# A change to a kernel

A Trainium2 kernel in raw Bass. Each change is traced through the code before it is run; then its result is given, and at the end why.

## The inputs

From the reference program:

~~~python
D_MODEL = 1024
BATCH = 1
SEQ = 1024
DEPTH = 2
DEC_BATCH = 8
DEC_SEQ = 1
PAST_LEN = 4096
PAGE_SIZE = 128
HEAD_DIM = 64
ROT_DIM = HEAD_DIM // 4
ROPE_THETA = 500000.0
DILATED_GROUPS = ((128, 1), (512, 4), (2048, 16))
N_GROUPS_A = len(DILATED_GROUPS)
N_HEADS_A = D_MODEL // HEAD_DIM
N_HEADS_B = D_MODEL // HEAD_DIM
N_KV_HEADS_B = 2
GQA_B = N_HEADS_B // N_KV_HEADS_B
WINDOW_B = 128
BLOCK_B = 128
D_FF = 2816
CONV_W = 3
N_MIXERS = 2
N_LAYERS_A = (DEPTH + 1) // 2
N_LAYERS_B = DEPTH // 2
ALPHA = (2.0 * DEPTH) ** 0.25
BETA = (8.0 * DEPTH) ** -0.25
LN_EPS = 1e-5
NEG_INF = -1e30
SCALE = 1.0 / math.sqrt(HEAD_DIM)
kernel_name = "hybrid_dilated_swa_sink_convffn_step"
~~~

The reference program's inputs, by name, type and shape:

~~~text
x_prompt: float32 [1, 1024, 1024]
x_sample: float32 [8, 1, 1024]
cache_a1: float32 [1, 8, 2, 128, 16, 64]
cache_a2: float32 [1, 8, 2, 512, 16, 64]
cache_a3: float32 [1, 8, 2, 2048, 16, 64]
cache_b: float32 [1, 8, 2, 128, 2, 64]
state_ffn: float32 [2, 8, 2, 2816]
w_qkv_a: float32 [1, 1024, 9216]
w_o_a: float32 [1, 1024, 1024]
w_qkv_b: float32 [1, 1024, 1280]
b_qkv_b: float32 [1, 1280]
sinks_b: float32 [1, 16]
w_o_b: float32 [1, 1024, 1024]
b_o_b: float32 [1, 1024]
w_up: float32 [2, 1024, 5632]
conv_w: float32 [2, 3, 2816]
conv_b: float32 [2, 2816]
w_down: float32 [2, 2816, 1024]
ln_g: float32 [2, 2, 1024]
ln_b: float32 [2, 2, 1024]
~~~

## The kernel

This version passes the check below. Parts that the changes do not touch are left out, as marked.

~~~python
import math
from contextlib import ExitStack
import numpy as np
import concourse.bass as bass
from concourse import mybir
F32 = mybir.dt.float32
F32R = mybir.dt.float32r
ALU = mybir.AluOpType
ACT = mybir.ActivationFunctionType
AX_X = mybir.AxisListType.X
P = 128
D = 1024
SEQ = 1024
NS = 8
T = SEQ + NS
PAST = 4096
HD = 64
# ... lines 18 to 21 left out
NG = len(GROUPS)
# ... lines 23 to 31 left out
KT = D // P
PAIRS = NH // 2
QT = SEQ // P
# ... lines 35 to 37 left out
CW = 352
KEYS = 128
def f32(ap):
    return ap.bitcast(F32)
def need(eng, sem, count):
    if isinstance(count, int) and count <= 0:
        return
    eng.wait_ge(sem, count)
# ... lines 46 to 55 left out
def take(ap, i):
    if isinstance(i, int):
        return ap[i]
    flat = ap[bass.ds(i, 1)]
# ... lines 60 to 63 left out
    pe.matmul(out, w_hi, x_hi, start=first, stop=False)
    pe.matmul(out, w_hi, x_lo, start=False, stop=False)
    return pe.matmul(out, w_lo, x_hi, start=False, stop=last)
# ... lines 67 to 91 left out
def pair_tokens(ap, g, s):
    if g == 0:
        return ap[:, 2 * P * s:2 * P * (s + 1)].rearrange("p (i q) -> p i q", i=2)
    if g == 1:
        return class_major(ap, g)[:, s, :].rearrange("p (i q) -> p i q", i=2)
# ... lines 97 to 103 stand in the diff
        def sb(name, shape, dt=F32):
            return ctx.enter_context(nc.sbuf_tensor("a_" + name, shape, dt))
        def ps(name):
# ... lines 107 to 114 stand in the diff
        mask = sb("mask", [P, 2 * P])
        mask3 = sb("mask3", [P, P])
        ident = sb("ident", [P, P])
        ev = sb("ev", [P, 2, CW])
        rot = sb("rot", [P, CW])
# ... lines 120 to 126 stand in the diff
        sr = sb("sr", [16, 2, NG, P])
        mt = sb("mt", [16, P])
# ... lines 129 to 135 left out
        with ExitStack() as lent:
            def sb_lent(name, shape, dt=F32R):
                return lent.enter_context(nc.sbuf_tensor("a_" + name, shape, dt))
            w_hi = sb_lent("w_hi", [P, 2, KT, P])
            w_lo = sb_lent("w_lo", [P, 2, KT, P])
# ... lines 141 to 151 left out
        s_const, s_xhi, s_xlo, s_sel, s_zero = (sem(x) for x in ("const", "xhi", "xlo", "selr", "zero"))
        x_in = [sem(f"x_in{i}") for i in range(KT)]
        w_in = [sem("w_in0"), sem("w_in1")]
        s_whi, s_wlo, s_gemm, s_evac = (sem(x) for x in ("whi", "wlo", "gemm", "evac"))
        s_shuf, s_t1, s_t2, s_qp, s_kq = (sem(x) for x in ("shuf", "t1", "t2", "qp", "kq"))
        kq_out = [sem("kq_out0"), sem("kq_out1")]
        s_vout, s_vtr, s_vev = (sem(x) for x in ("vout", "vtr", "vev"))
        s_scores, s_masked, s_probs, s_ptr, s_pt, s_pv, s_oev = (
            sem(x) for x in ("scores", "masked", "probs", "ptr", "pt", "pv", "oev"))
# ... lines 161 to 166 stand in the diff
            sem("d_" + x) for x in ("min", "exp", "step", "norm", "tr", "pts", "dn", "fin", "pn", "om", "ot"))
        k_unit = units_kv[:, 8]
        ring = [units_kv[:, k] for k in (9, 10, 11, 12)] + [raw[:, 0]]
        ring += [units_kv[:, k] for k in (0, 2, 4, 5, 1, 3, 8, 6, 7)]
        ring += [x.rearrange("p (a f) -> p a f", a=KT) for x in (
# ... lines 172 to 177 stand in the diff
        vs = flat[:, 0:192].rearrange("p (g m s) -> p g m s", g=NG, m=PAIRS)
        sel_h, sel_b, nmx, den = rot[:, 0:128], rot[:, 128:132], rot[:, 132:134], rot[:, 134:136]
        own = rot[:, 136:168].rearrange("p (m s) -> p m s", m=PAIRS)
# ... lines 181 to 188 left out
        dn = vt[:, 776:968].rearrange("p (h g m s) -> p h g m s", h=2, g=NG, m=PAIRS)
# ... lines 190 to 196 stand in the diff
        kc = KEYS + 1
        key_cols = pv_bank[:, 2 * P:4 * P].rearrange("p (h k) -> p h k", h=2)
        own_cols = gb[1][:, 0:2 * NG].rearrange("p (h g) -> p h g", h=2)
        units = [(g, b) for half in range(2) for g in range(NG) for b in range(4 * half, 4 * half + 4)]
# ... lines 201 to 206 stand in the diff
        def attends(u):
# ... lines 208 to 235 left out
        def fetch_stats(queue, q, arrived, *which):
            need(queue, s_stout, q * 16)
            for w in which:
                src = dram["st_scr"][w * 48:(w + 1) * 48, :].rearrange("(g h j) i -> g (h j i)", g=NG, h=2)
                queue.dma_start(sr[:, w, 0, :], src[0].rearrange("(r i) -> r i", i=P)).then_inc(arrived, 16)
                for h in range(2):
                    row = src[1, h * SEQ:(h + 1) * SEQ].rearrange("(c b j i) -> b j c i", c=4, b=2, i=32)
                    for b in range(2):
                        queue.dma_start(
                            sr[8 * h + 4 * b:8 * h + 4 * b + 4, w, 1, :].rearrange("j (c i) -> j c i", c=4),
                            row[b]).then_inc(arrived, 16)
                    row = src[2, h * SEQ:(h + 1) * SEQ].rearrange("(c j i) -> j c i", c=16, i=8)
                    queue.dma_start(sr[8 * h:8 * h + 8, w, 2, :].rearrange("j (c i) -> j c i", c=16),
                                   row).then_inc(arrived, 16)
# ... lines 250 to 256 stand in the diff
        def _(sp_e):
            def load_block(b):
                need(sp_e, s_wlo, b - 1)
                sp_e.dma_start(raw[:, b % 2], dram["w_a"][b].rearrange("p (k c) -> p k c", k=KT)).then_inc(w_in[b % 2], 16)
# ... lines 261 to 267 left out
            for dst, name in ((cos, "cos"), (sin, "sin"), (mask, "mask_a"), (mask3, "mask_c"), (ident, "ident")):
                sp_e.dma_start(dst[:, :], dram[name]).then_inc(s_const, 16)
# ... lines 270 to 279 left out
            def load_value(i):
# ... lines 281 to 298 left out
                    sp_e.wait_ge(s_ptr, 2 * (NU + i - 16))
# ... lines 300 to 306 stand in the diff
                if r < 3:
# ... lines 308 to 310 left out
            def body(u, i, s):
                q, g = pair_group(i)
                if attends(u):
                    roll(u)
                    if s == 0:
                        need(sp_e, s_evac, 9 * (i + 1))
                        sp_e.dma_start(dram["vT"][g][q * P:(q + 1) * P, :], vt[:, :]).then_inc(s_vout, 16)
# ... lines 318 to 340 left out
            sp_e.wait_ge(s_wlo, NB)
            sp_e.dma_start(diag, dram["diag0"]).then_inc(s_ddiag, 16)
            for k in (11, 14, 12, 13):
                load_value(k)
# ... lines 345 to 355 stand in the diff
        @block.scalar
        def _(act):
            def split_w(b):
                act.wait_ge(w_in[b % 2], 16 * (b // 2 + 1))
                need(act, s_gemm, 3 * (b - 1))
                act.copy(w_hi[:, b % 2], raw[:, b % 2]).then_inc(s_whi, 1)
            split_w(0)
            for i in range(KT):
                act.wait_ge(x_in[i], 16)
                act.copy(x_hi[:, i, :], o[:, (i % 6) // NG, i % NG, :]).then_inc(s_xhi, 1)
# ... lines 366 to 387 left out
            def evacuate_o(u):
# ... lines 389 to 394 left out
                src = pv_bank[:, 0:2 * P].rearrange("p (i q) -> p i q", i=2)
# ... lines 396 to 733 left out
        def _(pe):
# ... lines 735 to 766 left out
            def scores(u):
# ... lines 768 to 773 left out
                for j in range(2):
                    t, w0 = 2 * s + j, first_key(u, j)
                    for h in range(2):
                        rows = slice(HD * h, HD * h + HD)
# ... lines 778 to 780 left out
            def weigh_values(u):
# ... lines 782 to 786 left out
                for j in range(2):
                    need(pe, s_pt, 2 * u + j + 1)
                    b0 = first_key(u, j) // P
                    for b in range(b0, 2):
                        kt = 2 * s + j - 1 + b
                        for h in range(2):
                            c, rows = (2 * b + h) * P, slice(HD * h, HD * h + HD)
# ... lines 794 to 886 left out
            def value_four(n, x):
                half, g = divmod(n, NG)
# ... lines 889 to 901 stand in the diff
                    last.then_inc(s_val, 1)
            def spread_own():
                pe.wait_ge(s_dn, 1)
                pe.wait_ge(s_pt, 2 * NU)
                for half in range(2):
                    for g in range(NG):
                        dst = pt_bank[1][:, g * PAIRS * NS:(g + 1) * PAIRS * NS].rearrange("p (m s) -> p m s", s=NS)
                        last = pe.matmul(dst[:, :, 4 * half:4 * half + 4], sel_h, dn[:, half, g], start=True, stop=True)
                last.then_inc(s_dfin, 1)
            def gather_heads(half, part):
                pe.wait_ge(s_dom, half + 1)
                dst = pv_bank[:, 0:PAIRS * NS].rearrange("p (m s) -> p m s", s=NS)
# ... lines 914 to 938 left out
RING = 3
# ... lines 940 to 962 left out
def norm_block(stage, what, at):
# ... lines 964 to 966 left out
    if stage == 0:
        return end + 2 + at + (1 if what == "var" else 0)
    if what == "affine":
        at += 0.5
    return (26, 66)[stage - 1] + int(2 * at) if stage < NCH else end + 2 + int(2 * at)
def norm_steps(b):
    for stage in range(N_STAGES - 1):
# ... lines 974 to 993 stand in the diff
            return ctx.enter_context(nc.sbuf_tensor(f"t{layer}_" + name, shape, dt))
        def sem(name):
            return semaphore(nc, f"t{layer}_" + name, sems)
        g_bank, u_bank, z_bank, mean_bank, var_bank = banks[0:2], banks[2:4], banks[4:6], banks[6], banks[7]
        biased = layer == 1
# ... lines 999 to 1010 stand in the diff
        gtail = sb("gtail", [P, FT, 2 + NS])
        state = sb("state", [P, FT, 2, NS])
# ... lines 1013 to 1019 stand in the diff
        w_in = [sem(f"w_in{i}") for i in range(RING)]
        s_whi, s_blk = sem("whi"), sem("blk")
        s_wlo = [sem("wlo_pool"), sem("wlo_dve")]
        s_ze, s_zx, s_z, s_add, s_rows = (sem(x) for x in ("ze", "zx", "z", "add", "rows"))
        s_gev, s_hist, s_save, s_cv, s_conv, s_silu, s_mul, s_hhi, s_hlo = (
            sem(x) for x in ("gev", "hist", "save", "cv", "conv", "silu", "mul", "hhi", "hlo"))
        s_mean, s_zc, s_sq, s_red, s_var, s_sd, s_rstd, s_norm, s_xhi, s_y, s_yodd, s_ln, s_out = (
            sem(x) for x in ("mean", "zc", "sq", "red", "var", "sd", "rstd", "norm", "xhi", "y", "yodd", "lnd", "out"))
        def unit(c, m):
            return FT * c + m
        def hidden(parts, m, n):
            return parts[0][:, m, 0:n] if m < KT else parts[1][:, m - KT, 0:n]
        def prepared(parity):
# ... lines 1033 to 1038 stand in the diff
            return banks[z_index(kind, c, m) % 6] if kind == "o" else z_bank[m % 2]
        def before_in_bank(kind, c, m):
# ... lines 1041 to 1059 left out
        def stored(stage):
            return final and stage >= NCH
        def o_part(c, q):
# ... lines 1063 to 1069 stand in the diff
        def two(ap, k, n):
            return ap[:, 2 * k:2 * k + 2, 0:n]
# ... lines 1072 to 1074 left out
        def _(sp):
            def source(kind, m, j):
# ... lines 1077 to 1080 left out
                if kind == "p":
                    return dram["w_b"][AHEAD[m]]
# ... lines 1083 to 1091 stand in the diff
            def load_w(b):
                kind, c, m, j = slots[b]
                n = pieces(b) * P
# ... lines 1095 to 1109 stand in the diff
                        sp.dma_start(dst, dram[name][layer]).then_inc(s_const, 16)
                if kind == "o" and m == 5 and c + 1 < NCH:
                    for q in range(4):
                        load_o(c + 1, q)
                if stored(stage_of("d", c - 1)) and kind == "g" and m == 14:
                    store_y = c - 1
                    off, n = CHUNKS[store_y]
                    need(sp, s_y, KT * (NCH + store_y + 1))
# ... lines 1118 to 1124 stand in the diff
                sp.dma_start(views["nsink"], dram["sinks"].partition_broadcast(P)).then_inc(s_next, 16)
            need(sp, s_save, NCH * FT)
            sp.dma_start(dram["gT"][layer], gtail[:, :, :]).then_inc(s_out, 16)
            if final:
                off, n = CHUNKS[NCH - 1]
                for k in range(KT // 2):
                    need(sp, s_y, KT * (N_STAGES - 1) + k + 1)
                    need(sp, s_yodd, k + 1)
                    sp.dma_start(two(dram["yT"].rearrange("(m p) t -> p m t", p=P)[:, :, off:off + n], k, n),
                                 two(z[(N_STAGES - 1) % 2], k, n)).then_inc(s_out, 16)
            need(sp, s_out, 16 * (1 + NCH - 1 + KT // 2 if final else 1))
            if not final:
                sp.wait_ge(s_next, 16 * 6)
        @block.scalar
# ... lines 1139 to 1150 stand in the diff
                need(act, s_blk, b)
                act.activation(out_bank("o", c, m)[:, 0:n], out_bank("o", c, m)[:, 0:n], ACT.Identity,
# ... lines 1153 to 1157 left out
            def high_h(c, m):
                n = CHUNKS[c][1]
                act.wait_ge(s_mul, unit(c, m) + 1)
                act.copy(hidden(h_hi, m, n), acc[:, unit(c, m) % 3, 0:n]).then_inc(s_hhi, 1)
# ... lines 1162 to 1235 left out
                norm(N_STAGES - 1, what, k)
# ... lines 1237 to 1243 stand in the diff
                pool.wait_ge(s_whi, b + 1 - ready)
                pool.tensor_tensor(w_lo[:, b % RING, cols], raw[:, b % RING, cols],
                                   f32(w_hi[:, b % RING, cols]), ALU.subtract).then_inc(s_wlo[0], 1)
# ... lines 1247 to 1258 left out
            def low_h(c, m):
                n = CHUNKS[c][1]
                pool.wait_ge(s_hhi, unit(c, m) + 1)
                pool.tensor_tensor(hidden(h_lo, m, n), acc[:, unit(c, m) % 3, 0:n], f32(hidden(h_hi, m, n)),
                                   ALU.subtract).then_inc(s_hlo, 1)
            def norm(stage, what, k):
                n, zp, part = CHUNKS[stage % NCH][1], stage % 2, stage // NCH
                if what == "affine" and stored(stage) and stage == N_STAGES - 1:
                    m = 2 * k + 1
                    pool.wait_ge(s_norm, 4 * stage + k + 1)
                    pool.tensor_scalar(z[zp][:, m, 0:n], z[zp][:, m, 0:n], ln[:, part, 0, m:m + 1],
                                       ln[:, part, 1, m:m + 1], ALU.mult, ALU.add).then_inc(s_yodd, 1)
                if what == "affine" and not stored(stage):
                    for m in (2 * k, 2 * k + 1):
# ... lines 1273 to 1280 stand in the diff
                    low_h(c, m - 2)
                if kind == "d" and m == 0 and j == 0:
                    low_h(c, FT - 2)
                if b % 2 == 0 and ready <= b + 2 < N_BLOCKS:
                    split(b + 2)
# ... lines 1286 to 1289 left out
                if kind == "g":
                    if c == 0 and m == 0:
                        pool.wait_ge(s_set, 1)
# ... lines 1293 to 1315 left out
        def _(dve):
            def split(b):
# ... lines 1318 to 1324 stand in the diff
                dve.tensor_tensor(lo, src, f32(hi), ALU.subtract).then_inc(s_olo, 1)
            def residual(kind, c, m):
                zi, (off, n) = z_index(kind, c, m), CHUNKS[c]
                stage = stage_of(kind, c)
                dst = z[stage % 2][:, m, 0:n]
# ... lines 1330 to 1349 left out
            def convolve(c, m):
# ... lines 1351 to 1357 left out
                if c == NCH - 1:
                    ins = dve.scalar_tensor_tensor(out=acc[:, unit(c, m) % 3, k:n], in0=gbuf[:, mp, 2 + k:2 + n], scalar=tap(m, 2),
                                                   in1=state[:, m, 0, :], op0=ALU.mult, op1=ALU.add)
                chain(c, m, 0, ins)
                ins = dve.scalar_tensor_tensor(out=a, in0=gbuf[:, mp, 1:1 + k], scalar=tap(m, 1), in1=a,
# ... lines 1363 to 1414 left out
            def sample_rows():
                taps_of = lambda i: taps[:, :, i].unsqueeze(2).broadcast_to((P, FT, NS))
                old, new = state[:, :, 0, :], state[:, :, 1, :]
                dve.tensor_tensor(old, old, taps_of(0), ALU.mult).then_inc(s_rows, 1)
                dve.wait_ge(s_rows, 1)
                dve.tensor_tensor(old, old, taps_of(3), ALU.add)
                dve.tensor_tensor(new, new, taps_of(1), ALU.mult).then_inc(s_rows, 1)
                dve.wait_ge(s_rows, 2)
# ... lines 1423 to 1428 stand in the diff
            for b in range(n_blocks):
                kind, c, m, j = slots[b]
                if b % 2 == 1 and ready <= b + 2 < n_blocks:
                    split(b + 2)
# ... lines 1433 to 1454 left out
        def _(pe):
            def keep_busy(n):
# ... lines 1457 to 1463 stand in the diff
                if kind == "o":
                    if m == 0 and c > 0:
                        pe.wait_ge(s_olo, 4 * (c - staged) + 4)
                    need(pe, s_z, before_in_bank(kind, c, m) + 1)
                    return out_bank(kind, c, m), h_hi[c % 2][:, 0:KT, 0:n], h_lo[c % 2][:, 0:KT, 0:n]
# ... lines 1469 to 1486 left out
                return z_bank[m % 2], h_hi[part][:, a:a + nk, 0:n], h_lo[part][:, a:a + nk, 0:n]
            def multiply(b):
                kind, c, m, j = slots[b]
                n, nk, wp = CHUNKS[c][1], pieces(b), b % RING
                first, last_block = kind != "d" or j == 0, kind != "d" or j == 2
                need(pe, s_wlo[b % 2], lowered(b))
                out, xh, xl = operands(b)
                for kt in range(nk):
                    if b == 0 and kt % 2 == 0 and not staged:
                        pe.wait_ge(s_olo, kt // 2 + 1)
                    cols = slice(kt * P, (kt + 1) * P)
                    last = product(pe, out[:, 0:n], w_hi[:, wp, cols], w_lo[:, wp, cols], xh[:, kt], xl[:, kt],
                                   first and kt == 0, last_block and kt == nk - 1)
                last.then_inc(s_blk, 1)
            def project_ahead(b):
                i, wp = slots[b][2], b % RING
                pe.wait_ge(s_wlo[b % 2], lowered(b))
                for c in range(2):
# ... lines 1505 to 1507 left out
                    for kt in range(KT):
                        cols = slice(kt * P, (kt + 1) * P)
# ... lines 1510 to 1516 left out
            def norm(stage, what):
                n = CHUNKS[stage % NCH][1]
                if what == "mean":
                    if stage == 0:
# ... lines 1521 to 1531 stand in the diff
                multiply(b)
            for b in range(N_BLOCKS, n_blocks):
                project_ahead(b)
# ... lines 1535 to 1541 stand in the diff
        def sb(name, shape, dt=F32):
            return ctx.enter_context(nc.sbuf_tensor("b_" + name, shape, dt))
# ... lines 1544 to 1550 stand in the diff
        o_hi, o_lo = o_first
        k_hi = sb("k_hi", [P, SEQ], F32R)
        k_lo = sb("k_lo", [P, SEQ], F32R)
        q_hi = sb("q_hi", [P, 3, SEQ], F32R)
        q_lo = sb("q_lo", [P, 3, SEQ], F32R)
        v = sb("v", [P, QT, NKV_B, HD])
        ev = sb("ev", [P, 2, CW])
# ... lines 1558 to 1565 stand in the diff
        ts = sb("ts", [P, 3, 2, 2])
# ... lines 1567 to 1570 left out
        vb = raw[:, 2, :].rearrange("p (b f) -> p b f", b=NS)
# ... lines 1572 to 1579 stand in the diff
        pn, ot2 = (t2[:, a:a + PAIRS * NS].rearrange("p (m s) -> p m s", m=PAIRS) for a in (0, PAIRS * NS))
# ... lines 1581 to 1584 left out
        kd = raw[:, 0, :].rearrange("p (b k) -> p b k", b=NS)
        flat_ev = ev[:, :, :].rearrange("p a b -> p (a b)")
        om, pts = (flat_ev[:, a:a + 2 * P].rearrange("p (h c) -> p h c", h=2) for a in (0, 2 * P))
        kc = KEYS + 1
        gb = banks[6:8]
        gemm_bank = gb[0]
        s_bank, pt_bank, v_bank = banks[0:2], banks[2:4], banks[4:6]
        s_prep, s_vt = sem("prep"), sem("vt")
        w_in = [sem("w_in0"), sem("w_in1")]
        s_whi, s_wlo, s_gemm, s_evac = (sem(x) for x in ("whi", "wlo", "gemm", "evac"))
# ... lines 1595 to 1613 left out
        HELD = (0, 2, 1, 3)
# ... lines 1615 to 1656 left out
        def _(sp_e):
# ... lines 1658 to 1664 left out
            def store_o(n):
                need(sp_e, s_oev, PER * (n + 1))
                sp_e.dma_start(dram["o_scr"][n * P:(n + 1) * P, CW:SEQ], o[:, n % 2, :]
                               ).then_inc(o_out[n % 2] if n < PAIRS - 2 else s_stored, 16)
            def prepare(b):
                need(sp_e, s_wlo, NBLK - 4 if b == RING - 1 else NBLK - 3 + RING - 1 - b)
                sp_e.dma_start(raw[:, 1], dram["w_o1"][b]).then_inc(w_in[1], 16)
            load(3)
            load(4)
# ... lines 1674 to 1681 stand in the diff
                store(r)
            sp_e.wait_ge(s_vout, 16)
            sp_e.dma_start(vs[:, :], dram["vT_b"][:, SEQ:T]).then_inc(s_dvs, 16)
            def cached_keys():
                sp_e.wait_ge(s_wlo, NBLK - 3)
# ... lines 1687 to 1705 left out
        def _(act):
            def split(b):
                act.wait_ge(w_in[slot(b)], 16 * ((b - 3) // 2 + 1))
                act.wait_ge(s_gemm, b - 1 if b < 5 else 3 * (b - 3))
                act.copy(w_hi[:, slot(b)], raw[:, slot(b)]).then_inc(s_whi, 1)
# ... lines 1711 to 1714 left out
            def evacuate_v(ch):
# ... lines 1716 to 1718 left out
                src = (v_bank + gb)[ch]
                act.activation(vt[:, off:off + width], src[:, 0:width], ACT.Identity, bias=bias[:, AHEAD[V]:AHEAD[V] + 1]).then_inc(s_vt, 1)
            def evacuate(r):
                off, width, n = tokens(r)
                b = WEIGHTS[TURNS[r][0]]
                src = banks[HELD[r]] if r < 4 else gb[(r - 3) % 2]
# ... lines 1725 to 1729 left out
            def high(r):
# ... lines 1731 to 1734 left out
                elif n < width:
                    m = pair_of(r)
                    act.wait_ge(s_dz, 2)
                    for h in range(2):
                        rows = slice(HD * h, HD * h + HD)
# ... lines 1740 to 1747 left out
            def evacuate_o(s):
                n, j = divmod(s, PER)
                need(act, s_pv, 2 * s + 2)
                src, a, b = weighed(s), 2 * j * P, 2 * (j + 1) * P
# ... lines 1752 to 1818 left out
            def split(b):
                need(pool, s_whi, b - 2)
                need(pool, s_wlo, b - 3)
                pool.tensor_tensor(w_lo[:, slot(b)], raw[:, slot(b)], f32(w_hi[:, slot(b)]), ALU.subtract).then_inc(s_wlo, 1)
# ... lines 1823 to 1868 left out
        def _(dve):
            swap = [i ^ (ROT // 2) if i < ROT else i for i in range(32)]
            def split(b):
                need(dve, s_whi, b - 2)
                dve.tensor_tensor(w_lo[:, slot(b)], raw[:, slot(b)], f32(w_hi[:, slot(b)]), ALU.subtract).then_inc(s_wlo, 1)
# ... lines 1874 to 1944 left out
            def normalise():
# ... lines 1946 to 1950 left out
                for half in range(2):
                    last = dve.tensor_scalar(probs[:, half, :], probs[:, half, :], dden[:, half:half + 1], None, ALU.mult)
                last.then_inc(s_dnorm, 1)
                dve.wait_ge(s_dnorm, 1)
                for half in range(2):
                    last = dve.tensor_scalar(dn[:, half], own[:, :, :], probs[:, half, KEYS:kc], None, ALU.mult)
                last.then_inc(s_dn, 1)
# ... lines 1958 to 1964 stand in the diff
                    last = dve.tensor_reduce(om2[:, half, :], om[:, half].rearrange("p (k d) -> p d k", k=NKV_B), op=ALU.add,
# ... lines 1966 to 1971 left out
            def finish_samples():
                dve.wait_ge(s_dfin, 1)
                src = gemm_bank[:, PAIRS * NS:2 * PAIRS * NS].rearrange("p (m s) -> p m s", s=NS)
                dve.tensor_tensor(ot[:, :, :], src, ot2, ALU.add).then_inc(s_dot, 1)
# ... lines 1976 to 1997 left out
        def _(pe):
            def chunk(c):
# ... lines 2000 to 2007 left out
                for kt in range(KT):
                    cols = slice(kt * P, (kt + 1) * P)
# ... lines 2010 to 2012 left out
            def part(n, j):
                for k in range(PART * j, PART * (j + 1)):
# ... lines 2015 to 2020 left out
                    cols = slice(kt * P, (kt + 1) * P)
# ... lines 2022 to 2026 left out
            def scores(s):
# ... lines 2028 to 2032 left out
                for i in range(2):
                    t, w0 = 2 * j + i, first_key(s, i)
                    for h in range(2):
                        rows = slice(64 * h, 64 * h + 64)
# ... lines 2037 to 2084 left out
            def value_products():
                pe.wait_ge(s_dpts, 1)
                pe.wait_ge(s_dn, 1)
                for half in range(2):
                    for j in range(4):
                        rows = slice(32 * j, 32 * j + 32)
                        pe.matmul(gemm_bank[rows, 2 * P + half * P:3 * P + half * P], pts[:, half, rows], vb[:, 4 * half + j, :],
# ... lines 2092 to 2098 stand in the diff
                dst = gemm_bank[:, PAIRS * NS:2 * PAIRS * NS].rearrange("p (m s) -> p m s", s=NS)
                for half in range(2):
                    for x in range(2):
                        rows = slice(HD * x, HD * x + HD)
                        last = pe.matmul(dst[rows, :, 4 * half:4 * half + 4], om2[:, half, :], own_x[:, x], start=True, stop=True)
# ... lines 2104 to 2130 left out
def roll_pieces(dram, it):
    pieces = []
    for g, rows in ((2, 8), (1, 1), (0, 1), (3, 1)):
        src, dst = (dram["cache_b"], dram["roll_b"]) if g == 3 else (dram[f"cache{g}"], dram[f"roll{g}"])
# ... lines 2135 to 2147 left out
ROLLS = 4 * (4 * (8 + 3)) + 2
# ... lines 2149 to 2166 stand in the diff
            sp.wait_ge(s_roll, 16 * ROLLS)
def shape_constants():
    f = np.float32
    pos = np.concatenate([np.arange(SEQ), np.full(NS, PAST)]).astype(f)
# ... lines 2171 to 2174 left out
    half = ROT // 2
# ... lines 2176 to 2198 left out
    own = lambda want: ((b4[:, None, None] == seqs) & want & real[:, None, None]).astype(f)
# ... lines 2200 to 2232 left out
    for layer, w_o in enumerate((w_o_a[0], w_o_b)):
# ... lines 2234 to 2249 left out
def kernel(**inputs):
# ... lines 2251 to 2254 left out
    dram = {k: nc.dram_tensor(k, v.shape, F32, kind="ExternalInput").ap() for k, v in ins.items()}
    dram.update({k: nc.dram_tensor(k, s, F32, kind="ExternalOutput").ap() for k, s in OUTPUTS.items()})
    dram.update({k: nc.dram_tensor(k, s, F32, kind="Internal").ap() for k, s in SCRATCH.items()})
# ... lines 2258 to 2275 left out
~~~

## The check

Each version is built for the chip and then run in the instruction-level simulator with its race detector on. The run must end, and the outputs must be finite and agree with the reference within bounds. A version can fail by a data race, a semaphore race, a deadlock, NaN or inf, wrong values, a read of memory that it has not written, or a refusal by the build. The simulator fills memory that was never written with NaN and refuses most reads of bytes that still belong to an earlier tile.

## Change 1, to the kernel above

~~~diff
--- before.py
+++ after.py
@@ -97,7 +97,15 @@
     return class_major(ap, g)[:, 4 * s:4 * s + 4, :].rearrange("p (i c) q -> p i c q", i=2)
 def pair_shape(ap, g):
     return ap.rearrange("p i (c q) -> p i c q", c=2) if g == 2 else ap
-def mixer_a(nc, x_hi, x_lo, dram, s_roll):
+FIRST_AT = (T, T + CW, T + 2 * CW, T + 3 * CW, T + 4 * CW, 4 * T, 0, 3 * T)
+def first_rows(rows, p, n):
+    if n == 1:
+        return rows[:, FIRST_AT[p]:FIRST_AT[p] + CW].unsqueeze(1)
+    step = FIRST_AT[p + 1] - FIRST_AT[p]
+    return rows[:, FIRST_AT[p]:FIRST_AT[p] + 2 * step].rearrange("p (a b) -> p a b", a=2)[:, :, 0:CW]
+def samples_out(rows):
+    return rows[:, 2 * KT * CW:2 * KT * CW + PAIRS * NS].rearrange("p (m s) -> p m s", m=PAIRS)
+def mixer_a(nc, x_hi, x_lo, raw_ring, rows, dram, s_roll, s_stored):
     ctx = ExitStack()
     sems = []
     with ctx:
@@ -107,8 +115,8 @@
             return ctx.enter_context(nc.psum_tensor("a_" + name, [P, 512], F32))
         def sem(name):
             return semaphore(nc, "a_" + name, sems)
-        raw = sb("raw", [P, 2, KT, P])
-        v = sb("v", [P, QT, P])
+        raw = raw_ring[:, 0:2].rearrange("p a (k c) -> p a k c", k=KT)
+        v = raw_ring[:, 2].rearrange("p (t f) -> p t f", t=QT)
         vt = sb("vt", [P, T])
         cos = sb("cos", [P, T])
         sin = sb("sin", [P, T])
@@ -120,7 +128,7 @@
         qp = sb("qp", [P, 2, CW])
         sp = sb("sp", [P, 2, 2, 2, 2 * P])
         pt = sb("pt", [P, 2, 4 * P])
-        o = sb("o", [P, 2, NG, T])
+        o = rows[:, :].rearrange("p (a g t) -> p a g t", a=2, g=NG)
         fbm = sb("fbm", [P, NG, P])
         st = sb("st", [P, 2, 96])
         stT = sb("stT", [96, P])
@@ -161,6 +169,7 @@
         s_sttr, s_stcp, s_stout, s_srin, s_dve, s_dd, s_mw, s_f, s_fb, s_fbm, s_fbr, s_oout = (
             sem(x) for x in ("sttr", "stcp", "stout", "srin", "dve", "dd", "mw", "f", "fb", "fbm", "fbr", "oout"))
         s_rep, s_lst, s_lcp = (sem(x) for x in ("replicas", "last_stats", "last_copied"))
+        s_rows = sem("rows_in")
         s_dcon, s_dvs, s_ddiag, s_qz, s_gz, s_qbd, s_key, s_val, s_kadd, s_ownk, s_own = (
             sem("d_" + x) for x in ("con", "vs", "diag", "qz", "gz", "qbd", "key", "val", "kadd", "ownk", "own"))
         s_dmin, s_dexp, s_dstep, s_dnorm, s_dtr, s_dpts, s_dn, s_dfin, s_dpn, s_dom, s_dot = (
@@ -172,6 +181,7 @@
             sin[:, 0:D], sp[:, 0].rearrange("p b c d -> p (b c d)"), sp[:, 1].rearrange("p b c d -> p (b c d)"),
             pt[:, :, :].rearrange("p a b -> p (a b)"))] + [v[:, :, :]]
         RD = len(ring)
+        REUSED = (0, 1, 2, 3, 5)
         d_in = [sem(f"d_unit{i}") for i in range(RD)]
         s_kin = sem("d_key_in")
         flat = ev[:, :, :].rearrange("p a b -> p (a b)")
@@ -190,7 +200,8 @@
         pts = vt[:, 0:768].rearrange("p (h g r) -> p h g r", h=2, g=NG)
         flat_qp = qp[:, :, :].rearrange("p a b -> p (a b)")
         pn = flat_qp[:, 0:192].rearrange("p (g m s) -> p g m s", g=NG, m=PAIRS)
-        ot, ot2 = (flat_qp[:, a:a + 64].rearrange("p (m s) -> p m s", m=PAIRS) for a in (192, 256))
+        ot2 = flat_qp[:, 256:320].rearrange("p (m s) -> p m s", m=PAIRS)
+        ot = samples_out(rows)
         om = cos[:, 0:D]
         diag = raw[:, 1].rearrange("p a b -> p (a b)")
         v_banks = gb, s_bank
@@ -201,6 +212,8 @@
         NI = PAIRS * NG
         NB = NI * 3
         NU = NI * SUPER
+        def unit_at(i):
+            return i if i < RD else REUSED[i - RD]
         def steps(body):
             for u in range(-SUPER, NU + 2):
                 body(u, u // SUPER, u % SUPER)
@@ -250,7 +263,8 @@
         def store_merged(queue, p, tiles=slice(0, QT)):
             cols = slice(tiles.start * P, tiles.stop * P)
             need(queue, s_fbr, 8 * p + tiles.stop)
-            queue.dma_start(dram["o_scr"][p * P:(p + 1) * P, cols], o[:, p % 2, 0, cols]).then_inc(s_oout, 16)
+            queue.dma_start(dram["o_scr"][p * P:(p + 1) * P, cols], o[:, p % 2, 0, cols]
+                            ).then_inc(s_oout if p < PAIRS - 1 else s_stored, 16)
         ctx.callback(clear, nc, sems)
         block = ctx.enter_context(nc.Block())
         @block.sync
@@ -300,7 +314,7 @@
                 elif i > 16:
                     sp_e.wait_ge(s_pv, 2 * NU)
                 src = dram[f"cache{g}"][b, 1].rearrange("(k s) f -> k s f", s=DIL[g])[:, 0, :]
-                sp_e.dma_start(ring[i % RD], src.rearrange("k (a f) -> k a f", a=KT)).then_inc(d_in[i % RD], 16)
+                sp_e.dma_start(ring[unit_at(i)], src.rearrange("k (a f) -> k a f", a=KT)).then_inc(d_in[unit_at(i)], 16)
             def store_turned(i1, r):
                 q1, g1 = pair_group(i1)
                 off, width = CHUNKS[r % 3]
@@ -345,11 +359,19 @@
             store_merged(sp_e, PAIRS - 2)
             for k in range(15, len(units)):
                 load_value(k)
+            sp_e.wait_ge(s_val, 2)
+            sp_e.dma_start(raw_ring[:, 0], dram["w_o0"][0]).then_inc(s_rows, 16)
+            sp_e.wait_ge(s_lst, 2)
+            sp_e.wait_ge(s_oout, 16 * (PAIRS - 1))
+            for p in range(6):
+                if p == 5:
+                    sp_e.wait_ge(s_fbr, 8 * (PAIRS - 1) + 3)
+                sp_e.dma_start(first_rows(rows, p, 1)[:, 0, :], dram["o_scr"][p * P:(p + 1) * P, 0:CW]).then_inc(s_rows, 16)
             for layer in range(2):
                 sp_e.dma_start(dram["roll_ffn"][layer], dram["ffn_rows"][layer, :, 1, :]).then_inc(s_roll, 16)
             sp_e.wait_ge(s_dot, 1)
-            sp_e.dma_start(dram["o_scr"].rearrange("(m p) s -> p m s", p=P)[:, :, SEQ:T], ot).then_inc(s_oout, 16)
-            sp_e.wait_ge(s_oout, 16 * (PAIRS + 2))
+            sp_e.dma_start(dram["o_scr"].rearrange("(m p) s -> p m s", p=P)[:, :, SEQ:T], ot).then_inc(s_stored, 16)
+            sp_e.wait_ge(s_rows, 16 * 7)
             sp_e.wait_ge(s_vout, 16 * NI)
             sp_e.wait_ge(kq_out[0], 32 * NI)
             sp_e.wait_ge(kq_out[1], 16 * NI)
@@ -889,13 +911,13 @@
                 for j in range(4):
                     i = 4 * n + j
                     if x == 0:
-                        pe.wait_ge(d_in[i % RD], 16 * (i // RD + 1))
+                        pe.wait_ge(d_in[unit_at(i)], 16 * (i // RD + 1))
                 pe.wait_ge(s_dpts, 2)
                 if n == NG:
                     pe.wait_ge(s_masked, 4 * NU)
                 for j in range(4):
                     rows = slice(32 * j, 32 * j + 32)
-                    rhs = ring[(4 * n + j) % RD].rearrange("p a b -> p (a b)")[:, 512 * x:512 * x + 512]
+                    rhs = ring[unit_at(4 * n + j)].rearrange("p a b -> p (a b)")[:, 512 * x:512 * x + 512]
                     last = pe.matmul(v_banks[half][x][rows, :], pts[:, half, g, rows], rhs, start=(g == 0),
                                      stop=(g == NG - 1), tile_position=(0, 32 * j))
                 if x == 1:
@@ -974,20 +996,20 @@
         for what, k, at in NORM:
             if norm_block(stage, what, at) == b:
                 yield stage, what, k
-def mixer_b_constants(zb):
+def mixer_b_constants(rows):
     views, at = {}, 0
-    flat = zb[:, :, :].rearrange("p m c -> p (m c)")
     for name, size in (("cos", T), ("sin", T), ("mask", 2 * P), ("ident", P), ("nsink", NH), ("bias", 2 + PAIRS)):
-        views[name] = flat[:, at:at + size]
+        views[name] = rows[:, at:at + size]
         at += size
     return views
-def trunk(nc, x_hi, x_lo, banks, ring, zb, o_first, s_stored, dram, layer):
+def trunk(nc, x_hi, x_lo, banks, ring, rows, o_first, s_stored, dram, layer):
     ctx = ExitStack()
     sems = []
     final = layer == 1
     slots = trunk_slots(layer)
     n_blocks = len(slots)
     ready = RING if layer == 1 else 0
+    loaded = RING if layer == 1 else 1
     staged = 1 if layer == 1 else 0
     with ctx:
         def sb(name, shape, dt=F32):
@@ -999,12 +1021,13 @@
         h_hi = (o_first[0], sb("h_hi", [P, FT - KT, CW], F32R))
         h_lo = (o_first[1], sb("h_lo", [P, FT - KT, CW], F32R))
         raw, w_hi, w_lo = ring
-        z = [zb, sb("z", [P, KT, CW])]
+        z = [rows[:, i * KT * CW:(i + 1) * KT * CW].rearrange("p (m c) -> p m c", m=KT) for i in range(2)]
+        a = 2 * KT * CW + PAIRS * NS
+        rstd, mean_w = rows[:, a:a + CW], rows[:, a + CW:a + CW + P]
         sq2 = sb("sq2", [P, 2, CW])
         sq = sb("sq", [P, 2, CW])
         sums = sb("sums", [P, CW])
         sums2 = sb("sums2", [P, 2, CW])
-        rstd = sb("rstd", [P, CW])
         gbuf = sb("gbuf", [P, 2, CW + 2])
         acc = sb("acc", [P, 3, CW])
         hist = sb("hist", [P, FT, 2])
@@ -1013,7 +1036,6 @@
         taps = sb("taps", [P, FT, 4])
         ln = sb("ln", [P, 2, 2, KT])
         bias = sb("bias", [P, KT])
-        mean_w = sb("mean_w", [P, P])
         eps = sb("eps", [P, 1])
         s_const, s_bias, s_ohi, s_olo, s_set, s_next = (sem(x) for x in ("const", "bias", "ohi", "olo", "set", "next"))
         o_in = [sem(f"o_in{i}") for i in range(4)]
@@ -1033,6 +1055,8 @@
             return len(range(parity, ready, 2))
         def lowered(b):
             return b // 2 + 1 - prepared(b % 2)
+        def arrived(b):
+            return b // RING + 1 - (1 if b % RING < loaded else 0)
         def z_index(kind, c, m):
             return KT * stage_of(kind, c) + m
         def out_bank(kind, c, m):
@@ -1063,7 +1087,8 @@
             n = CHUNKS[c][1]
             stage = (h_hi, h_lo)[q // 2][1][:, KT + 2 * (q % 2):KT + 2 + 2 * (q % 2), 0:n]
             pair = slice(2 * q, 2 * q + 2)
-            return f32(stage), h_hi[c % 2][:, pair, 0:n], h_lo[c % 2][:, pair, 0:n]
+            src = f32(stage) if c > 0 else first_rows(rows, 2 * q, 2)
+            return src, h_hi[c % 2][:, pair, 0:n], h_lo[c % 2][:, pair, 0:n]
         def squared(stage, k, n):
             buf = (acc, sq2)[k - 2] if stage == N_STAGES - 1 and k > 1 else sq
             return buf[:, 0:2, 0:n]
@@ -1083,9 +1108,10 @@
                 return dram["w_down"][3 * m + j]
             def load_o(c, q):
                 off, n = CHUNKS[c]
-                need(sp, s_olo, 4 * (c - 1 - staged) + q + 1)
-                if staged and c == 1 and q == 0:
-                    sp.wait_ge(s_stored, 16 * 3)
+                if c == 1 and q == 0:
+                    sp.wait_ge(s_stored, 16 * 3 * (layer + 1))
+                if c > 1:
+                    sp.wait_ge(s_olo, 4 * (c - 1 - staged) + q + 1)
                 sp.dma_start(o_part(c, q)[0],
                              dram["o_scr"].rearrange("(m p) t -> p m t", p=P)[:, 2 * q:2 * q + 2, off:off + n]
                              ).then_inc(o_in[q], 16)
@@ -1095,15 +1121,11 @@
                 if b >= RING:
                     need(sp, s_wlo[(b - RING) % 2], lowered(b - RING))
                 sp.dma_start(raw[:, b % RING, 0:n], source(kind, m, j)[:, 0:n]).then_inc(w_in[b % RING], 16)
-            if not staged:
-                load_w(0)
-                for q in range(4):
-                    load_o(0, q)
             if biased:
                 sp.dma_start(bias[:, :], dram["bias_o"]).then_inc(s_bias, 16)
             for b in range(1, n_blocks):
                 kind, c, m, j = slots[b]
-                if b >= ready:
+                if b >= loaded:
                     load_w(b)
                 if b == 3:
                     for dst, name in ((state[:, :, :, :], "state"), (taps[:, :, :], "taps"), (ln[:, :, :, :], "ln")):
@@ -1118,7 +1140,7 @@
                     sp.dma_start(dram["yT"].rearrange("(m p) t -> p m t", p=P)[:, :, off:off + n],
                                  z[(NCH + store_y) % 2][:, :, 0:n]).then_inc(s_out, 16)
             if not final:
-                views = mixer_b_constants(zb)
+                views = mixer_b_constants(rows)
                 sp.wait_ge(s_blk, N_BLOCKS)
                 for part, name in (("cos", "cos"), ("sin", "sin"), ("mask", "mask_b"), ("ident", "ident"), ("bias", "bias_b")):
                     sp.dma_start(views[part], dram[name]).then_inc(s_next, 16)
@@ -1139,12 +1161,12 @@
         def _(act):
             def split(b):
                 cols = slice(0, pieces(b) * P)
-                act.wait_ge(w_in[b % RING], 16 * (b // RING + 1 - ready // RING))
+                need(act, w_in[b % RING], 16 * arrived(b))
                 need(act, s_blk, b - RING + 1)
                 act.copy(w_hi[:, b % RING, cols], raw[:, b % RING, cols]).then_inc(s_whi, 1)
             def split_o(c, q):
                 src, hi, _ = o_part(c, q)
-                act.wait_ge(o_in[q], 16 * (c + 1 - staged))
+                need(act, o_in[q], 16 * c)
                 act.copy(hi, src).then_inc(s_ohi, 1)
             def add_bias(b, c, m):
                 n = CHUNKS[c][1]
@@ -1237,7 +1259,7 @@
         @block.gpsimd
         def _(pool):
             pool.memset(hist[:, :, :], 0.0).then_inc(s_set, 1)
-            pool.memset(mean_w[:, :], 1.0 / D).then_inc(s_set, 1)
+            pool.memset(mean_w, 1.0 / D).then_inc(s_set, 1)
             pool.memset(eps[:, :], LN_EPS).then_inc(s_set, 1)
             def split(b):
                 cols = slice(0, pieces(b) * P)
@@ -1273,8 +1295,6 @@
                         pool.wait_ge(s_xhi, KT * stage + m + 1)
                         pool.tensor_scalar(z[zp][:, m, 0:n], z[zp][:, m, 0:n], ln[:, part, 0, m:m + 1],
                                            ln[:, part, 1, m:m + 1], ALU.mult, ALU.add).then_inc(s_y, 1)
-            if not ready:
-                split(0)
             for b in range(n_blocks):
                 kind, c, m, j = slots[b]
                 if kind == "g" and m > 1:
@@ -1318,7 +1338,7 @@
                 cols = slice(0, pieces(b) * P)
                 dve.wait_ge(s_whi, b + 1 - ready)
                 dve.tensor_tensor(w_lo[:, b % RING, cols], raw[:, b % RING, cols],
-                                  f32(w_hi[:, b % RING, cols]), ALU.subtract).then_inc(s_wlo[1], 1)
+                                  f32(w_hi[:, b % RING, cols]), ALU.subtract).then_inc(s_wlo[b % 2], 1)
             def split_o(c, q):
                 src, hi, lo = o_part(c, q)
                 dve.wait_ge(s_ohi, 4 * (c - staged) + q + 1)
@@ -1423,6 +1443,7 @@
                 dve.tensor_tensor(old, old, new, ALU.add).then_inc(s_rows, 1)
                 dve.wait_ge(s_rows, 3)
             if not staged:
+                split(0)
                 for q in range(4):
                     split_o(0, q)
                 split(1)
@@ -1457,7 +1478,7 @@
                 for _ in range(n):
                     pe.matmul(var_bank[:, 0:CW], x_hi[:, 0, 0:P], x_hi[:, 1, 0:CW], start=True, stop=True)
             if not staged:
-                keep_busy(30)
+                keep_busy(12)
             def operands(b):
                 kind, c, m, j = slots[b]
                 off, n = CHUNKS[c]
@@ -1521,11 +1542,11 @@
                         pe.wait_ge(s_set, 3)
                     pe.wait_ge(s_add, 7 * (stage + 1))
                     need(pe, s_zc, 4 * stage)
-                    pe.matmul(mean_bank[:, 0:n], mean_w[:, :], sums[:, 0:n], start=True, stop=True).then_inc(s_mean, 1)
+                    pe.matmul(mean_bank[:, 0:n], mean_w, sums[:, 0:n], start=True, stop=True).then_inc(s_mean, 1)
                 if what == "var":
                     pe.wait_ge(s_red, 4 * (stage + 1))
                     need(pe, s_sd, stage)
-                    pe.matmul(var_bank[:, 0:n], mean_w[:, :], sums2[:, 0, 0:n], start=True, stop=True).then_inc(s_var, 1)
+                    pe.matmul(var_bank[:, 0:n], mean_w, sums2[:, 0, 0:n], start=True, stop=True).then_inc(s_var, 1)
             for b in range(N_BLOCKS):
                 for stage, what, k in norm_steps(b):
                     norm(stage, what)
@@ -1535,7 +1556,7 @@
             if final:
                 for what, k in LAST:
                     norm(N_STAGES - 1, what)
-def mixer_b(nc, x_hi, x_lo, banks, ring, zb, o_first, s_stored, dram):
+def mixer_b(nc, x_hi, x_lo, banks, ring, rows, o_first, s_stored, dram):
     ctx = ExitStack()
     sems = []
     with ctx:
@@ -1544,7 +1565,7 @@
         def sem(name):
             return semaphore(nc, "b_" + name, sems)
         raw, w_hi, w_lo = ring
-        views = mixer_b_constants(zb)
+        views = mixer_b_constants(rows)
         cos, sin, mask, ident, nsink, bias = (views[name] for name in ("cos", "sin", "mask", "ident", "nsink", "bias"))
         o = sb("o", [P, 2, SEQ - CW])
         ot = sb("d_ot", [P, PAIRS, NS])
@@ -1558,8 +1579,9 @@
         rot = sb("rot", [P, CW])
         t2 = sb("t2", [P, CW])
         qp = sb("qp", [P, 2, CW])
-        sp = sb("sp", [P, 3, 2, 2, 2 * P])
-        vt = sp[:, 1:3].rearrange("p a b c d -> p (a b c d)")[:, 0:T]
+        sp_at = KT * CW
+        sp = rows[:, sp_at:sp_at + 3 * 8 * P].rearrange("p (a b c d) -> p a b c d", a=3, b=2, c=2)
+        vt = rows[:, sp_at + 8 * P:sp_at + 8 * P + T]
         pt = [sb(f"pt{i}", [P, 2, 4 * P]) for i in range(2)]
         nm0 = sb("nm0", [P, 3, 2, 2])
         nm = sb("nm", [P, 3, 2, 2])
@@ -1572,8 +1594,7 @@
         kown = sb("d_kown", [P, NS])
         vs = sb("d_vs", [P, NS])
         probs = sb("d_probs", [P, 2, KEYS + 1])
-        diag = sb("d_diag", [P, P])
-        sel_h = sb("d_sel_h", [P, P])
+        diag, sel_h = (rows[:, a:a + P] for a in (sp_at + 24 * P, sp_at + 25 * P))
         own = sb("d_own", [P, PAIRS, 4])
         own_x = sb("d_own_x", [P, 2, PAIRS, 4])
         dn = sb("d_dn", [P, 2, PAIRS, 4])
@@ -1674,8 +1695,8 @@
             store(0)
             sp_e.wait_ge(s_vt, 3)
             sp_e.dma_start(dram["vT_b"], vt).then_inc(s_vout, 16)
-            for dst, src in ((vb, dram["cache_b"][:, 1].rearrange("b k f -> k b f")), (diag[:, :], dram["diag1"]),
-                             (sel_h[:, :], dram["sel_h"]), (own[:, :, :], dram["own"]), (own_x[:, :, :, :], dram["own_x"]),
+            for dst, src in ((vb, dram["cache_b"][:, 1].rearrange("b k f -> k b f")), (diag, dram["diag1"]),
+                             (sel_h, dram["sel_h"]), (own[:, :, :], dram["own"]), (own_x[:, :, :, :], dram["own_x"]),
                              (sink[:, :], dram["sink_rows"])):
                 sp_e.dma_start(dst, src).then_inc(s_dcon, 16)
             for r in (2, 4):
@@ -1958,7 +1979,7 @@
             def own_heads():
                 dve.wait_ge(s_dval, 1)
                 for half in range(2):
-                    last = dve.tensor_tensor(om[:, half], gemm_bank[:, 2 * P + half * P:3 * P + half * P], diag[:, :], ALU.mult)
+                    last = dve.tensor_tensor(om[:, half], gemm_bank[:, 2 * P + half * P:3 * P + half * P], diag, ALU.mult)
                 dve.tensor_copy(t2[:, 0:PAIRS * NS], gemm_bank[:, 0:PAIRS * NS])
                 ordered(last)
                 for half in range(2):
@@ -2092,7 +2113,7 @@
                                   start=True, stop=True, tile_position=(0, 32 * j))
                 dst = gemm_bank[:, 0:PAIRS * NS].rearrange("p (m s) -> p m s", s=NS)
                 for half in range(2):
-                    last = pe.matmul(dst[:, :, 4 * half:4 * half + 4], sel_h[:, :], dn[:, half], start=True, stop=True)
+                    last = pe.matmul(dst[:, :, 4 * half:4 * half + 4], sel_h, dn[:, half], start=True, stop=True)
                 last.then_inc(s_dval, 1)
             def gather_heads():
                 pe.wait_ge(s_dom, 1)
@@ -2149,18 +2170,19 @@
 def build(nc, dram):
     x_hi = nc.alloc_sbuf_tensor("x_hi", [P, KT, T], F32R)
     x_lo = nc.alloc_sbuf_tensor("x_lo", [P, KT, T], F32R)
+    raw = nc.alloc_sbuf_tensor("raw", [P, RING, KT * P], F32)
+    rows = nc.alloc_sbuf_tensor("rows", [P, 2 * NG * T], F32)
     s_roll = nc.alloc_semaphore("rolled")
-    mixer_a(nc, x_hi, x_lo, dram, s_roll)
+    s_stored = nc.alloc_semaphore("stored")
+    mixer_a(nc, x_hi, x_lo, raw, rows, dram, s_roll, s_stored)
     banks = [nc.alloc_psum_tensor(f"bank{i}", [P, 512], F32) for i in range(8)]
-    ring = [nc.alloc_sbuf_tensor(name, [P, RING, KT * P], dt) for name, dt in (("raw", F32), ("w_hi", F32R), ("w_lo", F32R))]
-    zb = nc.alloc_sbuf_tensor("zb", [P, KT, CW], F32)
+    ring = [raw] + [nc.alloc_sbuf_tensor(name, [P, RING, KT * P], F32R) for name in ("w_hi", "w_lo")]
     o_first = [nc.alloc_sbuf_tensor(name, [P, KT, CW], F32R) for name in ("o_hi", "o_lo")]
-    s_stored = nc.alloc_semaphore("stored")
     for layer in range(2):
         if layer:
-            mixer_b(nc, x_hi, x_lo, banks, ring, zb, o_first, s_stored, dram)
+            mixer_b(nc, x_hi, x_lo, banks, ring, rows, o_first, s_stored, dram)
         names = {"w_o": f"w_o{layer}", "w_up": f"w_up{layer}", "w_down": f"w_down{layer}"}
-        trunk(nc, x_hi, x_lo, banks, ring, zb, o_first, s_stored, {**dram, **{k: dram[v] for k, v in names.items()}}, layer)
+        trunk(nc, x_hi, x_lo, banks, ring, rows, o_first, s_stored, {**dram, **{k: dram[v] for k, v in names.items()}}, layer)
     with nc.Block() as block:
         @block.sync
         def _(sp):
~~~

### Trace

1. Diff in order.
- `first_rows`, `FIRST_AT`, `samples_out`: new views of `rows` [P, 6192].
- `mixer_a`: `raw` and `v` move into `raw_ring`, `o` into `rows`, `ot` into `rows`. Adds semaphore `s_rows`, plus `REUSED` and `unit_at`. The last pair's stores and the samples' store count on `s_stored`.
- SP tail of `mixer_a`: loads `w_o0[0]` into `raw_ring[:, 0]` and six row pieces into `rows`.
- `trunk`: `z`, `rstd` and `mean_w` become parts of `rows`. Adds `loaded` and `arrived`. Removes `load_w(0)` and `load_o(0, q)`. The `s_stored` wait becomes `16 * 3 * (layer + 1)`.
- Block 0's low split leaves Pool, `split(0)` goes to DVE, and DVE's increment becomes `s_wlo[b % 2]`. `keep_busy` is 12.
- `mixer_b`: `sp`, `vt`, `diag` and `sel_h` become parts of `rows`.
- `build`: allocations are moved.

2. Do the row pieces land correctly? T = 1032 and CW = 352, so `FIRST_AT` = (1032, 1384, 1736, 2088, 2440, 4128, 0, 3096). `o[:, 0, 0]` starts at 0 and `o[:, 1, 0]` at 3096, so merged pairs 6 and 7 are already in place. For two pieces: q=0 and q=1 have step 352; q=2 has step 1688, covering 2440 to 5816, with its second piece at 4128; q=3 has step 3096, covering 0 to 6192. All are in bounds.

3. Do those loads overwrite live data? Pieces 0 to 4 cover 1032..2792, which is groups 1 and 2 of parity 0 (pair 6). SP waits for `s_oout` at 112, i.e. pairs 0 to 6 stored, and the pair 6 store itself waits for `s_fbr` 56. Piece 5 covers 4128..4480, group 1 of pair 7, columns 0..351. `s_fbr` 59 means that tiles 0 to 2 (columns 0..383) are merged. The `o_scr` rows 0 to 5 that are read were stored under the same 112. This is ordered.

4. The new `ot` is 5632..5696, group 2 of pair 7, columns 472..535. Its DVE writer in `mixer_a` and the merge are in left-out lines, so that order cannot be judged.

5. Unit reuse. The printed ring parts give 4+1+9+4+1 = 19 entries for 24 units. Units 19 to 22 take slots 0 to 3 and unit 23 takes slot 5. Slot 4 and slot 5 both served four n=1, freed at `s_val` 2. `d_in[5]` is waited for at 16, then at 32. `raw_ring[:, 0]` was unit 4, and the weight load waits for `s_val` 2. The reuse wait inside `load_value` is left out, but the same four covers both slots.

6. Store counts. Formerly PAIRS+2 = 10 increments: seven pairs, two pieces of pair 7, one for the samples. Now 7 go to `s_oout` (waited for as 112) and 3 to `s_stored` (48). Layer 1 adds two `store_o` and presumably one sample store, giving 96, which matches `16 * 3 * 2`. `s_stored` is not in `sems`, so it is not cleared. `s_rows` ends at 16*7 and that is waited for.

7. In trunk 0, can z overwrite sources still in use? `z[0]` is 0..2815 and `z[1]` is 2816..5631. Stage 0 writes z only after block 0, whose products wait for `s_olo` 1 to 4, so all `first_rows` reads are over. The late pair 7 store reads 3096..4119. `z[1]` is first written for chunk 1, whose load waits for `s_stored` 48. `ot` lies in 5632..5695, which is between `z[1]` and `rstd` (5696..6047). `mean_w` ends at 6176, below 6192.

8. `mixer_b`: constants take 2474 floats, below `sp_at` 2816. `sp` is 2816..5887, `diag` 5888..6015, `sel_h` 6016..6143, and `vt` 3840..4871 inside `sp`, as before. These fit.

9. Space in the trunk, bytes per partition:
- x 66048, ring 36864, rows 24768, o_first 22528, h tails 39424: 189632.
- sq2 and sq 5632, sums 1408, sums2 2816, gbuf 2832, acc 4224: 206544.
- hist 176, gtail 880, state 1408, taps 352, ln 128, bias 32, eps 4: 209524.

The Trainium skill's SBUF page gives about 208 KiB usable. The sum stays about 3,300 below.

10. `arrived`, layer 0: b=0 gives 0 and is skipped, since `mixer_a` waited for the load. b=1 and b=2 give 1; b=3 gives 3//3+1-1 = 1, the first real load on `w_in[0]`. Layer 1: b=3 gives 1. These match the increments.

11. The `s_wlo` counts. DVE runs `split(0)`, which waits for `s_whi` >= 1 and increments `s_wlo[0]`, then four `split_o` and `split(1)`, which increments `s_wlo[1]`. Pool still does the even blocks from 2. The totals still agree: `lowered(0)` = 1, `lowered(2)` = 2. Does the order agree as well? Formerly Pool alone incremented `s_wlo[0]`, in its own order 0, 2, 4. Now there are two incrementing engines.

12. What holds Pool's first increment behind DVE's? Pool does three memsets and enters the loop. At b=0 the kind is "o", so neither `low_h` applies, and `b % 2 == 0 and ready <= b + 2` calls `split(2)`. Its only wait is `pool.wait_ge(s_whi, b + 1 - ready)`, which is `s_whi` >= 3. That is raised by ACT copies.

13. Does ACT's copy of block 2 imply DVE's `split(0)`? ACT's `split(2)` waits for `w_in[2]` >= 16, and `need(act, s_blk, 0)` is no wait. SP's `load_w(2)` has b < RING, so no `s_wlo` wait. Nothing in these functions waits for DVE or for block 0. ACT's loop is in left-out lines; by the printed waits, its copy of block 2 is free to run ahead of block 0, as a ring of three intends.

14. The waiter: for block 0 PE executes `need(pe, s_wlo[0], 1)`. Either DVE's `split(0)` or Pool's `split(2)` can bring it to 1. If Pool comes first, PE reads `w_lo[:, 0]` while DVE may not have written it. The later `s_olo` waits are below the first product's other operands: at kt=0 PE waits for `s_olo` >= 1, from DVE after its `split(0)`. Correction to the harm: DVE's queue is FIFO and `split_o(0, 0)` follows, so the data are in practice likely written. The wait on `s_wlo[0]` still has two unordered increments that can meet it. The same applies to SP's wait for 1 before reloading `raw[:, 0]` for b=3: after Pool's increment alone, the load could overwrite `raw[:, 0]` while DVE still reads it.

15. `mixer_b` shows an ordering that serves for a shared semaphore with waits for less than its total: its Pool split has `need(pool, s_wlo, b - 3)`. The trunk's Pool split has no such line.

16. Weighing. Layout, stores, space and counts close. The open place is the unseen order of `ot` against the merge. The found fault is in trunk 0: `s_wlo[0]` raised by DVE and Pool with no order between them, and waits at 1 that either meets. It holds whatever the timing, since a race detector judges ordering. The forecast is a semaphore race; a left-out ACT wait could save it, though no printed line does.

Verdict before the run: it fails with a semaphore race (chance of passing: 13 in 100).

### Result

The version failed with a semaphore race.

~~~text
SemaphoreRace: Pool (I-18141) increments semaphore 117:t0_wlo_pool from 1 to 2 and is not ordered after SP (I-16252)'s wait for it >= 1, which can be met by DVE (I-19100) (incremented it to 1) and also by this update: on hardware the wait may pass after either.
~~~

## Trying a fix

Step 14 found this fault, with steps 11 to 13. Semaphore `t0_wlo_pool` is `s_wlo[0]`: DVE's `split(0)` takes it to 1, Pool's `split(2)` to 2, and SP's wait for 1 guards `raw[:, 0]`. Pool must follow DVE's increment, which one Pool wait for 1 supplies to every waiter.

~~~diff
--- before.py
+++ after.py
@@ -1262,4 +1262,6 @@
             pool.memset(mean_w, 1.0 / D).then_inc(s_set, 1)
             pool.memset(eps[:, :], LN_EPS).then_inc(s_set, 1)
+            if not ready:
+                pool.wait_ge(s_wlo[0], 1)
             def split(b):
                 cols = slice(0, pieces(b) * P)
~~~

Only DVE's `split(0)` can satisfy Pool's new wait, so every Pool increment is ordered after the one that SP and PE count. DVE needs only `s_whi` 1 there, which Pool does not supply, so no cycle forms; counts and space stay unchanged. Layer 1 skips the wait. What remains is a hidden second fault in the new views of `rows`, in `mixer_b` or a later stage, whose left-out lines cannot be checked. Chance of passing: 86 in 100.

The patched version passed the check.

The run confirms that the trunk's counts still agree and that no second fault shows; the patched version was not run on a chip. The patch cures the fault: Pool's increments now follow the one that the waits count. It gives up an overlap, since Pool's `split(2)` can no longer run beside DVE's `split(0)`. Layer 1 skips the wait, and there DVE raises `s_wlo[1]` alone. The printed lines show no other place to mend.

## Why change 1 failed

The rule for a wait for at least a count: an increment that it did not count is safe when ordered after the wait, or after the increments that the wait counted. Here Pool's was ordered after neither. Before the change Pool alone raised `s_wlo[0]`, in its own order, so the order of one queue protected these waits.

By the printed waits a chip can be harmed: after Pool's increment alone, SP's load may overwrite `raw[:, 0]` under DVE's read. Not run; ACT's loop is left out.

The trace in hindsight. Steps 11 to 14 decided it, and step 14's SP case is the pair in the message. One claim of step 14 is false, and was softened there to "likely written": "PE reads `w_lo[:, 0]` while DVE may not have written it". PE waits for `s_olo` >= 1 ahead of the first `product`, and that increment comes from a DVE instruction behind `split(0)` on a strict FIFO queue, so PE's data are protected; SP's reload is the exposed access. The byte sum recounts as 209524. Step 13 rests on ACT's left-out loop, step 5 on the left-out wait in `load_value`, and step 6 on a presumed sample store. Step 4's doubt about `ot` is in the patched version too, which passed the check; that says nothing about a chip.

To carry over. When one block's work moves to another engine while keeping its old counting semaphore, list every engine that now increments it and check, for each wait, the buffer-reuse wait of the loading queue included, that any increment it does not count is ordered after the wait or after the increments it does count.
